# A change to a kernel

A Trainium2 kernel in raw Bass. Each change is traced through the code before it is run; then its result is given, and at the end why.

## The inputs

From the reference program:

~~~python
D_MODEL = 1024
BATCH = 1
SEQ = 512
DEPTH = 2
GRID_W = 64
Q_BLOCK = 128
N_BRANCHES = 4
BRANCH_WIDTH = 256
A_Q_HEADS = 4
A_KV_HEADS = 2
A_HEAD_DIM = 64
ROPE_THETA = 10000.0
SSM_HEADS = 4
SSM_HEAD_DIM = 64
SSM_GROUPS = 2
SSM_STATE = 128
SSM_CONV = 5
SSM_CHUNK = 128
DIFF_HEADS = 4
DIFF_QK_DIM = 32
DIFF_V_DIM = 64
REL_BUCKETS = 32
REL_MAX_DIST = 128
SGU_GROUPS = 4
SGU_GROUP_DIM = 64
SGU_CHUNK = 128
N_EXPERTS = 16
EC_CAPACITY = 2
D_FF_EXPERT = 1024
PLE_DIM = 256
EPS = 1e-6
IN_SIZES = (
    A_Q_HEADS * A_HEAD_DIM, A_KV_HEADS * A_HEAD_DIM, A_KV_HEADS * A_HEAD_DIM,
    SSM_HEADS * SSM_HEAD_DIM, SSM_HEADS * SSM_HEAD_DIM,
    SSM_GROUPS * SSM_STATE, SSM_GROUPS * SSM_STATE, SSM_HEADS, SSM_HEADS,
    DIFF_HEADS * 2 * DIFF_QK_DIM, DIFF_HEADS * 2 * DIFF_QK_DIM, DIFF_HEADS * DIFF_V_DIM,
    2 * SGU_GROUPS * SGU_GROUP_DIM,
)
IN_WIDTH = sum(IN_SIZES)
CONV_CH = SSM_HEADS * SSM_HEAD_DIM + 2 * SSM_GROUPS * SSM_STATE
HEAD_DIM = 64
BLOCK = 128
def setup_inputs(seed=0):
    out = dict(first_inputs(seed))
    for name, value in second_inputs(seed + 1).items():
        if name != "x":
            out[name + "_2"] = value
    return out
def setup_inputs(seed=0):
    import zlib
    import numpy as np
    out = dict(_drawn_inputs(seed))
    spreads = {}
    factors = {'g_qnorm': 8.0,
     'g_knorm': 8.0,
     'd_skip': 3.976,
     'g_sgu': 2.807,
     'b_spatial': 2.767,
     'g_ple': 4.825,
     'norm_g_2': 8.0,
     'b_ada_2': 6.608,
     'sinks_2': 64.0,
     'w_br_a_2': 2.898,
     'w_br_b_2': 2.775}
    for name, (base, spread) in spreads.items():
        noise = np.random.default_rng([zlib.crc32(name.encode()), seed]).standard_normal(out[name].shape)
        drawn = base * np.exp(spread * noise) if base else spread * noise
        out[name] = __import__('jax').numpy.asarray(drawn.astype(out[name].dtype))
    for name, factor in factors.items():
        out[name] = (out[name] * factor).astype(out[name].dtype)
    return out
~~~

## The kernel

This version passes the check below. Parts that the changes do not touch are left out, as marked.

~~~python
# ... lines 1 to 4 stand in the diff
from concourse import mybir
F32 = mybir.dt.float32
F32R = mybir.dt.float32r
ACT = mybir.ActivationFunctionType
ALU = mybir.AluOpType
AX_X = mybir.AxisListType.X
P = 128
S = 512
NT = S // P
D = 1024
KD = D // P
# ... lines 16 to 45 left out
        self.bank = 0
# ... lines 47 to 55 left out
        self.counts, self.name, self.value = {}, None, 0
    def add(self, name):
        self.name = name
        self.value = self.counts[name] = self.counts.get(name, 0) + 1
        return 1
def mixer_kernel(nc, a, out):
    with ExitStack() as ctx:
# ... lines 63 to 66 left out
        X = sb("residual", [P, NT, D])
# ... lines 68 to 80 left out
        Zr = sb("projected", [P, NT * IN1])
# ... lines 82 to 88 left out
        R = sb("branches", [P, 7680])
        work_at = (nc.sbuf_base + 31) // 32 * 32
        T = sb("work", [P, 6144])
# ... lines 92 to 96 left out
        PS = ctx.enter_context(nc.psum_tensor("ps", [P, 8, 512], F32))
# ... lines 98 to 104 left out
        swap, twice, twice_swap, minus_tri, minus_ones = (consts[:, (7 + i) * P + 65:(8 + i) * P + 65] for i in range(5))
        cos_T, sin_T = rope_T[:, 0, :], rope_T[:, 1, :]
# ... lines 107 to 114 left out
        x_saved = nc.dram_tensor("residual_scratch", (S, D), F32, kind="Internal").ap()
# ... lines 116 to 119 left out
        def load_constants():
# ... lines 121 to 123 left out
            with nc.Block() as block:
                @block.sync
                def _(e):
                    e.dma_start(rel, a["rel_bias"]).then_inc(s["inputs_loaded"], 16)
                    e.dma_start(onehot, a["c_onehot"]).then_inc(s["inputs_loaded"], 16)
                    e.dma_start(X[:, :, :], a["x"][0, :, :].rearrange("(t p) d -> p t d", p=P)).then_inc(s["landed_0"], 16)
                    e.dma_start(consts[:, :], a["c_mats"]).then_inc(s["landed_0"], 16)
                    e.wait_ge(s["stage_b"], 2)
                    e.dma_start(bias_rows.rearrange("h (b n) -> h b n", b=2), rows).then_inc(s["stored"], 16)
                    e.wait_ge(s["stored"], 16)
                    e.wait_ge(s["landed_0"], 32)
                @block.tensor
                def _(e):
                    e.wait_ge(s["inputs_loaded"], 32)
                    for c in range(2):
                        e.matmul(PS[0:4, c, :], rel, onehot[:, c * 512:(c + 1) * 512], start=True, stop=True).then_inc(s["stage_c"], 1)
                @block.scalar
                def _(e):
                    for c in range(2):
                        e.wait_ge(s["stage_c"], c + 1)
                        e.activation(rows[:, c, :], PS[0:4, c, :], ACT.Copy).then_inc(s["stage_b"], 1)
# ... lines 145 to 152 left out
        turned = T[:, 1024:3072].rearrange("p (b n) -> p b n", b=4)
        def turn_to_float32(e, s, n, scale_col=None, bias_col=None):
            for j in range(n):
# ... lines 156 to 158 left out
                dst, src = turned[:, j % 4, :], PS[:, j % 4, :]
# ... lines 160 to 180 left out
        def exact_products(e, dst, t, slot, kh, width, halves=2):
# ... lines 182 to 188 left out
        def norm_stage(loads, scale_col, bias_col=None, experts_of=None, save=False, slabs=None, ple=None):
# ... lines 190 to 192 left out
            with nc.Block() as block:
                @block.sync
                def _(e):
# ... lines 196 to 213 left out
                def _(e):
# ... lines 215 to 239 left out
                def _(e):
# ... lines 241 to 264 left out
                def _(e):
                    if ple is not None:
                        e.wait_ge(slot_loaded[2], EXPERT_LOADS + 32)
                        for t in range(NT):
                            for k in range(2):
                                e.matmul(PS[:, 4 + t, :], p_T[:, k, t * P:(t + 1) * P], ple_side[:, k, :], start=k == 0, stop=k == 1)
                    e.wait_ge(s["scaled_by_scalar"], 2)
                    e.wait_ge(s["scaled_by_vector"], 2)
                    turn_tensor(e, s, [[U[:, t, k * P:(k + 1) * P] for t in range(NT)] for k in range(KD)], free="lo_ready" if bias_col is None else "turned_taken_scalar")
# ... lines 274 to 549 left out
                        e.wait_ge(s["dense_ready"], step_of_tile(o) + 1)
# ... lines 551 to 650 left out
                def _(e):
                    e.memset(x_pad[:, :, 0:2], 0.0).then_inc(s["pool_ready"], 1)
                    e.memset(x_pad[:, :, 514:516], 0.0).then_inc(s["pool_ready"], 1)
                    for i, (d, t) in enumerate(pairs):
                        v = decay[:, d, t, :, :]
                        e.wait_ge(s["stage_h"], i + 1)
                        e.tensor_tensor(v, v, delta[:, t, 4 * d:4 * d + 4].unsqueeze(2).to_broadcast([P, 4, P]), ALU.mult).then_inc(s["stage_done"], 1)
                        if d:
                            both = decay[:, 0, t, :, :]
                            e.wait_ge(s["stage_done"], i + 1)
                            e.tensor_tensor(both, both, v, ALU.add).then_inc(s["pool_ready"], 1)
                    e.wait_ge(s["xc_ready"], 6)
                    for t in range(NT):
                        e.wait_ge(s["turned_taken_scalar"], t + 1)
                        e.tensor_tensor(h4(Y[:, t, :]), h4(tok[:, t, 0:256]), spread_h(dskip), ALU.mult).then_inc(s["pool_ready"], 1)
# ... lines 666 to 668 left out
                    def inner(ins):
                        ins.then_inc(s["vector_step"], st.add("vector_step"))
# ... lines 671 to 839 left out
                    e.scalar_tensor_tensor(ada[:, 8:16], ada[:, 8:16], 1.0, g_ada, ALU.add, ALU.mult).then_inc(s["merged_ready"], 1)
        def embedding_stage(l):
# ... lines 842 to 844 left out
            with nc.Block() as block:
                @block.sync
                def _(e):
                    signals.zero_other(e)
                    for kh in range(2):
                        if kh:
                            e.wait_ge(s["lo_ready"], 1)
                        land(e, s, kh, a["w_ple_gate"][l, kh * 512:(kh + 1) * 512, 512:1024], 512)
                        if not kh:
                            e.dma_start(ple_side[:, :, :], ple_side_w(l, 1)).then_inc(s["side_landed"], 16)
                @block.tensor
                def _(e):
# ... lines 857 to 872 left out
                def _(e):
# ... lines 874 to 889 left out
                def _(e):
# ... lines 891 to 921 left out
        def load_expert_weights(e, l, i2, u):
            mat, half, kh = u % 12 // 4, u // 2 % 2, u % 2
# ... lines 924 to 929 left out
        def route_stage(l):
# ... lines 931 to 938 left out
            with nc.Block() as block:
                @block.sync
                def _(e):
                    signals.zero_other(e)
                    e.wait_ge(s["product_ready"], 1)
                    for v in range(6, 8):
                        load_expert_weights(e, l, 0, v)
                @block.tensor
                def _(e):
# ... lines 948 to 965 left out
                def _(e):
                    e.wait_ge(s["product_ready"], 1)
                    e.activation(scores_T, PS[0:N_EXP, 3, :], ACT.Copy).then_inc(s["product_taken"], 1)
                    e.wait_ge(s["max_ready"], 1)
                    e.activation(aff, aff, ACT.Exp).then_inc(s["exp_done"], 1)
                    e.wait_ge(s["stage_d"], 1)
                    e.activation(aff_T, PS[0:N_EXP, 1, :], ACT.Copy).then_inc(s["stage_e"], 1)
                @block.gpsimd
                def _(e):
                    e.memset(ones_row, 1.0).then_inc(s["pool_ready"], 1)
                @block.vector
                def _(e):
# ... lines 978 to 1013 left out
        def expert_stage(l, gain_col):
# ... lines 1015 to 1020 left out
            with nc.Block() as block:
                @block.sync
                def _(e):
                    signals.zero_other(e)
                    for u in range(8, 24):
                        e.wait_ge(s["weights_free"], u - 7)
                        load_expert_weights(e, l, 0, u)
                    with e.Fori(1, n_pairs // 2) as i2:
                        for u in range(24):
                            e.wait_ge(s["weights_free"], i2 * 24 + (u - 7))
                            load_expert_weights(e, l, i2, u)
                    for kh in range(2):
                        e.wait_ge(s["weights_free"], 12 * n_pairs - (7 - kh))
                        e.dma_start(landing[:, kh, :].rearrange("p (k n) -> p k n", k=4), a["w_ple_gate"][l, kh * 512:(kh + 1) * 512, 0:512].rearrange("(k p) n -> p k n", p=P)).then_inc(slot_loaded[kh], 16)
                    e.wait_ge(s["weights_free"], 12 * n_pairs - 5)
                    e.dma_start(p_T, a["p"][l, :, :, :]).then_inc(slot_loaded[2], 16)
                    e.dma_start(ple_side[:, :, :], ple_side_w(l, 0)).then_inc(slot_loaded[2], 16)
                @block.tensor
                def _(e):
# ... lines 1040 to 1046 left out
                    def pair(i2, par, last):
# ... lines 1048 to 1054 left out
                        def products(v):
                            mat, half, kh = v // 4, (v // 2) % 2, v % 2
# ... lines 1057 to 1083 left out
                        for q in range(8):
                            t, half = q // 2, q % 2
# ... lines 1086 to 1098 left out
                def _(e):
                    with e.Fori(0, n_pairs) as i:
                        e.wait_ge(s["rotated"], i + 1)
                        e.activation(spread[:, :], PS[:, 4, :], ACT.Copy).then_inc(s["output_ready"], 1)
                        e.wait_ge(s["weights_free"], i * 12 + 4)
                        e.activation(sig2, PS[:, 0:2, :], ACT.Sigmoid).then_inc(s["stage_c"], 1)
                        e.wait_ge(s["stage_e"], i * 2 + 1)
                        e.activation(hid_T[:, 0:512], PS[:, 6, :], ACT.Copy).then_inc(s["stage_f"], 1)
                        e.wait_ge(s["weights_free"], i * 12 + 12)
                        e.wait_ge(s["pool_ready"], i + 1)
                        e.activation(result_hi[:, :, :], PS[:, 4:6, :], ACT.Copy, scale=slot_weight).then_inc(s["output_taken"], 1)
                @block.vector
                def _(e):
# ... lines 1112 to 1116 left out
                    def pair(i, last):
                        e.wait_ge(s["rotated"], i + 1)
# ... lines 1119 to 1134 left out
                        for q in range(8):
                            t, half = q // 2, q % 2
# ... lines 1137 to 1146 left out
        def layer2_stage(l):
            s = signals.stage()
            Xf = X[:, :, :].rearrange("p t d -> p (t d)")
            def tiles(ap, n):
                return ap.rearrange("p (c n) -> p c n", c=n)
            cq_T, ck_T, cv = tiles(Zr[:, 0:2048], 4), tiles(Zr[:, 2048:4096], 4), tiles(Zr[:, 4096:6144], NT)
            aq_T, ak_T, av = cq_T, ck_T, cv
            bq_T, bk_T, bv = tiles(Xf[:, 0:2048], 4), Xf[:, 2048:2560], tiles(Xf[:, 2560:3072], NT)
# ... lines 1155 to 1161 stand in the diff
            sg = tiles(T[:, 5120:6144], 2)
            Pr, Sl, PT = tiles(T[:, 0:2048], 4), tiles(T[:, 2048:4096], 4), tiles(T[:, 4096:5120], 2)
            row_out, tmp_out = T[:, 0:1024], T[:, 1024:1536].rearrange("p (b n) -> p b n", b=2)
# ... lines 1165 to 1169 left out
            steps, ready, silus = [], {}, []
# ... lines 1171 to 1174 left out
            def step(kind, taker, gives=None, **kw):
                taken = counted("dense_scalar" if taker == "S" else "dense_vector")
                if kind == "silu":
                    kw["sigmoid"] = counted("dense_scalar")[1]
                    kw["n"] = len(silus)
                    kw["before"] = silus[-2] if len(silus) >= 2 else None
                    silus.append(taken[1])
                steps.append(dict(kind=kind, taken=taken, by=taker, **kw))
                if kind in ("rope", "dup_add"):
                    taken = counted("rotated")
# ... lines 1185 to 1192 stand in the diff
            def copy_pair(name, first, dst, by, scale=1.0):
                q = weights(name)
                for h in range(2):
                    step("copy", by[h], (name, first + h), slab=q, half=h, dst=dst[:, first + h, :], rows=P, scale=scale)
            def silu(k, q, h):
                step("silu", "V", ("silu", k), slab=q, half=h, dst=BRT2[:, k, :], rows=P)
            def token_quarter(name, half, dst, by):
# ... lines 1200 to 1207 stand in the diff
            copy_pair("cq", 0, cq_T, "SV", 0.125)
            copy_pair("ck", 0, ck_T, "VS")
            token_quarter("cv", 0, cv, "VV")
# ... lines 1211 to 1228 left out
            dots = [(t, h) for t in range(1, NT) for h in range(4)]
# ... lines 1230 to 1255 left out
            q = weights("bg3")
            silu(7, q, 0)
            dot(10)
# ... lines 1259 to 1265 stand in the diff
            spent, part = 0, 0
            for i, st in enumerate(steps):
# ... lines 1268 to 1275 left out
            place("weigh", 7)
            stick_free = len(steps)
            for p in range(0, 4, 2):
# ... lines 1279 to 1289 stand in the diff
            q = weights("ag3")
            silu(3, q, 0)
            a_dense = list(range(stick_free, len(steps)))
# ... lines 1293 to 1305 left out
            first_of, last_of = {}, {}
            for i, st in enumerate(steps):
                if "slab" in st:
# ... lines 1309 to 1323 stand in the diff
                for i in woven[n * 16 // 20:(n + 1) * 16 // 20]:
                    place("dense", i)
                place("attend", j)
# ... lines 1327 to 1335 left out
            assert r == len(rounds) and order.index(("rounds", r - 1)) < order.index(("attend", 16))
            def await_tile(e, key):
                e.wait_ge(s[ready[key][0]], ready[key][1])
# ... lines 1339 to 1347 stand in the diff
                return slice(at[kb] + (q0 - kb) * P, at[kb] + (NT - kb) * P)
            def await_bank(e, i):
                if i is not None:
                    e.wait_ge(s[steps[i]["taken"][0]], steps[i]["taken"][1])
# ... lines 1352 to 1356 left out
                return (jobs[j]["t"] + 1 - jobs[j]["k0"]) * P
            with nc.Block() as block:
# ... lines 1359 to 1369 stand in the diff
                            for g in (2 * lag, 2 * lag + 1):
                                if g >= 2:
                                    e.wait_ge(s["side_ready"], g - 1)
                                e.dma_start(side[:, g % 2, :, :], a["w_sides_2"][l, g, :, :, :]).then_inc(side_landed[g % 2], 16)
                        if q == slabs - 4:
                            e.wait_ge(s["output_taken"], 8)
                            e.dma_start(X[:, :, :], x_saved.rearrange("(t p) d -> p t d", p=P)).then_inc(s["x_loaded"], 16)
                            e.dma_start(row_out, gate_saved[l, :].partition_broadcast(P)).then_inc(s["x_loaded"], 16)
                @block.tensor
                def _(e):
                    def products(dst, lhs, rhs, ks):
                        for k in ks:
                            for m in range(3):
                                ins = e.matmul(dst, lhs(k, m), rhs(k, m), start=k == 0 and m == 0, stop=k == KD - 1 and m == 2)
                        return ins
# ... lines 1385 to 1390 stand in the diff
                                e.wait_ge(s["slab_lo"], st["slab"])
                            w_hi, w_lo = ring_hi[:, st["slab"] % 3, :], ring_lo[:, st["slab"] % 3, :]
                        if "needs" in st:
                            await_tile(e, st["needs"])
# ... lines 1395 to 1397 left out
                            ins = products(PS[0:st["rows"], b, :], lambda k, m: (lo if m == 1 else hi)[:, k, :], lambda k, m: (T_lo if m == 2 else T_hi)[:, k, :], range(KD))
                        elif kind == "tok":
# ... lines 1400 to 1407 stand in the diff
                            for t in range(NT):
                                ins = e.matmul(PS[:, b, 4 * t:4 * t + 4], ikw[64:68, t * P:(t + 1) * P], ident[64:68, 64:68], start=True, stop=True)
                        elif kind == "turn_bv":
                            for t in range(NT):
                                ins = e.transpose(PS[:, b, t * P:(t + 1) * P], bv_T[:, t * P:(t + 1) * P], ident)
                        elif kind == "dots":
                            t, h = st["t"], st["h"]
                            r0 = 64 * (h % 2)
                            await_tile(e, ("iq", h // 2, "rotated"))
                            await_tile(e, ("ik", 0, "rotated"))
                            ins = e.matmul(PS[:, b, 0:(t + 1) * P], iq_T[r0:r0 + 64, h // 2, t * P:(t + 1) * P], ik_T[r0:r0 + 64, 0:(t + 1) * P], start=True, stop=True)
                        elif kind == "out":
                            hi, lo = k_cols(w_hi, slice(0, 256)), k_cols(w_lo, slice(0, 256))
                            c = slice(st["t"] * P, (st["t"] + 1) * P)
                            for ks in (range(KD - 1), range(KD - 1, KD)):
                                if st["i"] == 0:
                                    e.wait_ge(s["merged_ready"], ks[-1] + 1)
                                ins = products(PS[:, b, 0:256], lambda k, m: (merged2_lo if m == 2 else merged2_hi)[:, k, c], lambda k, m: (lo if m == 1 else hi)[:, k, :], ks)
                        ins.then_inc(s["dense_ready"], 1)
# ... lines 1427 to 1438 left out
                    def logits(h):
                        p, r0 = h // 2, 64 * (h % 2)
                        await_tile(e, ("cq", p))
                        await_tile(e, ("ck", p))
# ... lines 1443 to 1465 left out
                    def attend(j):
# ... lines 1467 to 1488 left out
                        def logits(x):
                            job = jobs[x]
                            t, k0 = job["t"], job["k0"]
                            if t == 0:
                                await_tile(e, job["q"] + ("rotated",))
                                await_tile(e, job["k"] + ("rotated",))
                            if x:
                                e.wait_ge(s["logits_taken"], 2 * x)
# ... lines 1497 to 1508 left out
                    for what, n in order:
# ... lines 1510 to 1516 left out
                                weigh(n - 1)
                        elif what == "weigh":
                            weigh(n)
                        elif what == "attend":
                            attend(n)
                @block.scalar
                def _(e):
                    st_ = Tally()
                    evicted, last = set(), -1
                    def to_hi(q):
# ... lines 1527 to 1534 left out
                    def dense(i):
# ... lines 1536 to 1538 left out
                    def evict(i):
                        if i < 0 or i in evicted:
                            return
                        evicted.add(i)
                        st = steps[i]
# ... lines 1544 to 1550 stand in the diff
                            e.activation(st["dst"], PS[:, b, 0:256], ACT.Copy).then_inc(s["dense_scalar"], 1)
                        elif kind == "turn_bv":
                            e.activation(bv, PS[:, b, :].rearrange("p (t n) -> p t n", t=NT), ACT.Copy).then_inc(s["dense_scalar"], 1)
                        elif kind == "silu":
                            if st["before"] is not None:
                                e.wait_ge(s["dense_vector"], st["before"])
# ... lines 1557 to 1573 left out
                    def front(h):
# ... lines 1575 to 1582 left out
                        e.activation(v, z, ACT.Abs).then_inc(s["scalar_step"], st_.add("scalar_step"))
                        e.wait_ge(s[st_.name], st_.value)
                        e.activation(v, v, ACT.Exp, scale=-1.0).then_inc(s["scalar_step"], st_.add("scalar_step"))
                        e.wait_ge(s[st_.name], st_.value)
# ... lines 1587 to 1590 left out
                    def attend(j):
# ... lines 1592 to 1630 left out
                def _(e):
                    st_ = Tally()
# ... lines 1633 to 1636 left out
                    def merged_to_lo(c):
                        e.wait_ge(s["merged_hi"], c + 1)
                        e.scalar_tensor_tensor(merged2_lo[:, c, :], merged2[:, c, :], 0.5, merged2_hi[:, c, :].bitcast(F32), ALU.mult, ALU.subtract).then_inc(s["merged_ready"], 1)
                    def inner(ins):
                        ins.then_inc(s["vector_step"], st_.add("vector_step"))
                    def dense(i):
# ... lines 1643 to 1645 left out
                    def evict(i):
                        if i < 0 or i in evicted:
                            return
                        evicted.add(i)
                        st = steps[i]
# ... lines 1651 to 1658 stand in the diff
                            else:
                                e.tensor_scalar(st["dst"], PS[0:st["rows"], b, :], st["scale"], None, ALU.mult).then_inc(s["dense_vector"], 1)
                        elif kind == "tok":
                            e.tensor_copy(st["dst"], PS[:, b, 0:256]).then_inc(s["dense_vector"], 1)
# ... lines 1663 to 1685 stand in the diff
                            t, h, j = st["t"], st["h"], st["j"]
                            n = (t + 1) * P
                            e.wait_ge(s["dense_scalar"], st["taken"][1])
# ... lines 1689 to 1698 left out
                        elif kind == "gate":
                            g, n, c = st["g"], st["n"], st["c"]
                            e.wait_ge(s["dense_scalar"], st["taken"][1])
# ... lines 1702 to 1714 left out
                        elif kind == "out":
                            t, c = st["t"], slice((st["i"] // 4) * 256, (st["i"] // 4 + 1) * 256)
                            if st["i"] == 0:
                                e.wait_ge(s["x_loaded"], 32)
                            e.tensor_tensor(tmp_out[:, i % 2, :], PS[:, b, 0:256], row_out[:, c], ALU.mult).then_inc(s["dense_vector"], 1)
                            e.wait_ge(s["dense_vector"], st["taken"][1])
# ... lines 1721 to 1734 left out
                    def attend(j):
# ... lines 1736 to 1784 left out
                    def pick(r):
                        t, first = rounds[r]
                        v = keep[t]
                        for _r in range(2):
                            e.wait_ge(s[st_.name], st_.value)
                            inner(e.max(top, v))
                            e.wait_ge(s[st_.name], st_.value)
                            inner(e.match_replace(v, top, v, TAKEN))
                        if first + 2 == P // 8:
                            e.wait_ge(s[st_.name], st_.value)
# ... lines 1795 to 1814 left out
                    e.wait_ge(s[st_.name], st_.value)
# ... lines 1816 to 1818 left out
        def late_stage(l):
# ... lines 1820 to 1825 left out
            QK, Pr, PT, sg = tiles(T[:, 0:2048], 4), tiles(T[:, 2048:4096], 4), tiles(T[:, 4096:5120], 2), tiles(T[:, 5120:6144], 2)
            side = rope_T[:, :, :].rearrange("p c (k n) -> p c k n", k=2)
# ... lines 1828 to 1833 stand in the diff
            q_ssq, q_var, q_root, q_rstd = (small[:, 32 * i:32 * i + 24] for i in range(4))
            lam_init, lam_dots, lam_exp, lam = small[:, 128:130], small[:, 130:132], small[:, 132:134], small[:, 134:135]
# ... lines 1836 to 1841 left out
            steps, ready, order = [], {}, []
            counts = {"dense_scalar": 0, "dense_vector": 0}
            def step(kind, by, gives=None, **kw):
                name = "dense_scalar" if by == "S" else "dense_vector"
                counts[name] += 1
                steps.append(dict(kind=kind, taken=(name, counts[name]), by=by, **kw))
                if gives is not None:
                    ready[gives] = steps[-1]["taken"]
                order.append(("dense", len(steps) - 1))
            def place(what, n=0):
                order.append((what, n))
            def turn(gives, col, dst, by, after=None):
                step("turn", by, gives, srcs=[Z[:, t, col:col + P] for t in range(NT)], dst=dst, after=after)
            branch_of = late_branch
            def gate(g):
                step("gate", "S", None, g=g, n=branch_of[g // 8], c=g % 8, slab=g // 2, half=g % 2)
# ... lines 1858 to 1879 left out
            place("qk_scale", 2)
            gate(4)
            step("turn", "S", ("wst",), srcs=[ws[:, g, :] for g in range(4)], dst=wst[:, :, :], after=("stored", 96))
# ... lines 1883 to 1892 stand in the diff
                step("spatial", "V", ("spatial", g), g=g)
            place("lam_b")
            gate(6)
# ... lines 1896 to 1916 left out
            first_of, last_of = {}, {}
# ... lines 1918 to 1924 left out
            J = len(jobs)
            def per_unit(x):
                return 2 * (x + 1) if x < 8 else 16 + x - 7
            def await_tile(e, key):
                e.wait_ge(s[ready[key][0]], ready[key][1])
            def k_cols(v, c):
                return v.rearrange("p (k n) -> p k n", k=KD)[:, :, c]
            with nc.Block() as block:
                @block.sync
                def _(e):
# ... lines 1935 to 1941 left out
                    e.dma_start(rope, a["c_rope"].rearrange("c (t p) n -> p c t n", p=P)).then_inc(s["inputs_loaded"], 16)
# ... lines 1943 to 1949 left out
                    load_side(1)
                    for h in range(4):
# ... lines 1952 to 1960 stand in the diff
                            e.wait_ge(s["side_ready"], 2 * (q - 2))
                            load_side(q - 1)
                @block.tensor
                def _(e):
# ... lines 1965 to 1969 left out
                    def dense(i):
                        st = steps[i]
                        kind, b = st["kind"], i % 2
                        if i >= 2:
                            e.wait_ge(s[steps[i - 2]["taken"][0]], steps[i - 2]["taken"][1])
                        if "slab" in st:
                            e.wait_ge(s["slab_lo"], st["slab"] + 1)
# ... lines 1977 to 1983 left out
                        elif kind == "spatial":
                            g = st["g"]
                            e.wait_ge(s["stage_g"], NT)
                            await_tile(e, ("wst",))
# ... lines 1988 to 1990 left out
                        else:
                            c = slice(st["t"] * P, (st["t"] + 1) * P)
                            for ks in (range(KD - 1), range(KD - 1, KD)):
                                if st["i"] == 0:
                                    e.wait_ge(s["merged_ready"], ks[-1] + 1)
                                ins = products(PS[:, b, 0:256], lambda k, m: (merged_lo if m == 2 else merged_hi)[:, k, c], lambda k, m: (lo if m == 1 else hi)[:, k, :], ks)
                        ins.then_inc(s["dense_ready"], 1)
# ... lines 1998 to 2011 left out
                    def attend(j):
# ... lines 2013 to 2070 left out
                def _(e):
                    st_ = Tally()
# ... lines 2073 to 2101 left out
                    def dense(i):
# ... lines 2103 to 2105 left out
                    def attend(j):
# ... lines 2107 to 2163 left out
                def _(e):
                    st_ = Tally()
                    evicted, last = set(), -1
                    def inner(ins):
                        ins.then_inc(s["vector_step"], st_.add("vector_step"))
# ... lines 2169 to 2173 left out
                    def merged_to_lo(c):
                        e.wait_ge(s["merged_hi"], c + 1)
                        e.scalar_tensor_tensor(merged_lo[:, c, :], sums[:, c, :], 0.5, merged_hi[:, c, :].bitcast(F32), ALU.mult, ALU.subtract).then_inc(s["merged_ready"], 1)
                    def evict(i):
# ... lines 2178 to 2182 left out
                        if kind == "gate":
                            g, c = st["g"], st["c"]
                            v = sg[:, g % 2, :]
                            e.wait_ge(s["dense_scalar"], st["taken"][1])
# ... lines 2187 to 2205 left out
                        e.wait_ge(s["dense_ready"], i + 1)
                        if kind == "turn":
                            e.tensor_copy(st["dst"], PS[:, b, :]).then_inc(s["dense_vector"], 1)
                        elif kind == "spatial":
                            g = st["g"]
# ... lines 2211 to 2220 stand in the diff
                        evict(i - 1)
                    def attend(j):
# ... lines 2223 to 2257 left out
                                e.scalar_tensor_tensor(wide[(u + m) % 4], PS[:, 2 + m, :], 32 ** -0.5, bias_tiles[:, h, 384 - P * t:896 - P * t], ALU.mult, ALU.add).then_inc(s["logits_taken"], 1)
# ... lines 2259 to 2361 left out
        def row_norm_stage(gain_name, store):
# ... lines 2363 to 2366 left out
            with nc.Block() as block:
                @block.sync
                def _(e):
                    signals.zero_other(e)
                    e.dma_start(gain, a[gain_name].partition_broadcast(P)).then_inc(s["inputs_loaded"], 16)
                    if not store:
                        e.dma_start(rope_T[:, :, :], a["c_rope_T"]).then_inc(s["side_landed"], 16)
                        e.wait_ge(s["side_landed"], 16)
                    if store:
                        for t in range(NT):
                            e.wait_ge(s["stage_a"], t + 1)
                            e.dma_start(out[0, t * P:(t + 1) * P, :], X[:, t, :]).then_inc(s["stored"], 16)
                        e.wait_ge(s["stored"], 16 * NT)
                @block.scalar
                def _(e):
                    st = Tally()
                    for t in range(NT):
                        if t:
                            e.wait_ge(s[st.name], st.value)
                        e.activation(junk, X[:, t, :], ACT.Square, accum_out=ssq[:, t:t + 1]).then_inc(s["scalar_step"], st.add("scalar_step"))
                    e.wait_ge(s["var_ready"], 1)
                    e.activation(root, var, ACT.Sqrt).then_inc(s["root_ready"], 1)
                @block.vector
                def _(e):
                    e.wait_ge(s["scalar_step"], NT)
                    e.tensor_scalar(var, ssq, 1.0 / D, EPS, ALU.mult, ALU.add).then_inc(s["var_ready"], 1)
                    e.wait_ge(s["root_ready"], 1)
                    e.reciprocal(rstd, root).then_inc(s["rstd_ready"], 1)
                    e.wait_ge(s["rstd_ready"], 1)
                    e.wait_ge(s["inputs_loaded"], 16)
                    for t in range(NT):
                        e.scalar_tensor_tensor(X[:, t, :], X[:, t, :], rstd[:, t:t + 1], gain, ALU.mult, ALU.mult).then_inc(s["stage_a"], 1)
                    e.wait_ge(s["stage_a"], NT)
        def clear_stage():
            s = signals.stage()
            with nc.Block() as block:
                @block.sync
                def _(e):
                    signals.zero_other(e)
# ... lines 2406 to 2430 left out
def shape_constants():
# ... lines 2432 to 2435 left out
    swap = (i[:, None] == other[None, :]).astype(np.float32)
# ... lines 2437 to 2445 left out
    rows, cols = np.floor(pos / 64), pos % 64
    (c0, s0), (c1, s1) = table(rows.astype(np.float32), 32), table(cols.astype(np.float32), 32)
    c2, s2 = table(pos, 64)
    rope = np.stack([np.concatenate([c0, c1], 1), np.concatenate([s0, s1], 1)]).astype(np.float32)
# ... lines 2450 to 2462 left out
def kernel(**inputs):
# ... lines 2464 to 2476 left out
    def by_rank(v, axis, start, groups, ranks):
        lead, tail = v.shape[:axis], v.shape[axis + 1:]
        n = groups * ranks * 64
        index = (slice(None),) * axis
        cut = v[index + (slice(start, start + n),)].reshape(lead + (groups, ranks, 64) + tail)
        turned = _np.swapaxes(cut, axis, axis + 1).reshape(lead + (n,) + tail)
# ... lines 2483 to 2518 left out
    for name, value in laid.items():
# ... lines 2520 to 2526 left out
~~~

## The check

Each version is built for the chip and then run in the instruction-level simulator with its race detector on. The run must end, and the outputs must be finite and agree with the reference within bounds. A version can fail by a data race, a semaphore race, a deadlock, NaN or inf, wrong values, a read of memory that it has not written, or a refusal by the build. The simulator fills memory that was never written with NaN and refuses most reads of bytes that still belong to an earlier tile. The race detector takes semaphore waits and drains, with what follows from them, as order. Queue order serves between TensorE's matmuls and transposes, except in the row-tile case below; on another engine it does not order a compute instruction's write after an earlier compute instruction's read, whatever the distance. It also counts as data races, when nothing orders them, two engines on one PSUM bank and 32-partition quadrant, reads included; two matmuls from different row tiles of one tiling mode into one bank and quadrant; and two Pool instructions in which different Q7 cores both read or both write the same 16 partitions, the cores being counted from each operand's start partition. A wait on an engine's compute instruction covers its earlier compute instructions. Most reads of SBUF or PSUM bytes last written under another tensor's name are refused, padding included.

## Change 1, to the kernel above

~~~diff
--- before.py
+++ after.py
@@ -1,4 +1,5 @@
 from contextlib import ExitStack
+import itertools
 import math
 import numpy as np
 import concourse.bass as bass
@@ -1155,7 +1156,8 @@
             iq_T, ik_T = tiles(R[:, 6144:7168], 2), R[:, 7168:7680]
             side = R[:, 6144:7168].rearrange("p (b k n) -> p b k n", b=2, k=4)
             keep = {1: Xf[:, 3072:3328], 2: Zr[:, 10240:10624], 3: Zr[:, 10624:11136]}
-            ikw, bv_T, rot = Zr[:, 6144:6656], Zr[:, 6656:7168], Zr[:, 7168:7680]
+            ikw, bv_T, rot = Zr[:, 6144:6656], Zr[:, 6656:7168], [Zr[:, 7168:7680], Xf[:, 3584:4096]]
+            dup_rot = Zr[:, 10624:11136]
             th = tiles(Zr[:, 7680:8704], 2)
             ln, wt = tiles(T[:, 0:2560], 2), tiles(T[:, 2560:5120], 2)
             relu = tiles(T[:, 5120:6144], 2)
@@ -1185,8 +1187,9 @@
                     steps[-1]["rotated"] = taken[1]
                 if gives is not None:
                     ready[gives] = taken
+                    given_at[gives] = len(steps) - 1
                 return len(steps) - 1
-            slab_cols = []
+            given_at, slab_cols = {}, []
             def weights(cols):
                 slab_cols.append(cols)
                 return len(slab_cols) - 1
@@ -1200,8 +1203,11 @@
                 q = weights(name)
                 for t in range(NT):
                     step("tok", by[t % 2], (name, half, t), slab=q, t=t, dst=dst[:, t, half * 256:(half + 1) * 256])
+            ropes = []
             def rope(name, k, tile):
                 step("rope", "V", (name, k, "rotated"), tile=tile, needs=(name, k))
+                steps[-1].update(turn=len(ropes), index=len(steps) - 1)
+                ropes.append(steps[-1])
             order = []
             def place(what, n):
                 order.append((what, n))
@@ -1259,7 +1265,7 @@
             dot(11)
             rope("bq", 3, bq_T[:, 3, :])
             silu(0, q, 1)
-            cost = {"rope": 9, "dup": 9, "dup_add": 9, "dots": 6, "turn_iw": 3, "turn_bv": 4}
+            cost = {"rope": 0, "dup": 9, "dup_add": 9, "dots": 6, "turn_iw": 3, "turn_bv": 4}
             total = sum(cost.get(st["kind"], 33) for st in steps[4:])
             head = total / 8
             stops = [(h * head + at, what, h) for h in range(8) for at, what in ((0, "logits"), (0, "front"), (67, "logs"), (150, "sums"), (167, "subtract"), (200, "back"))]
@@ -1279,11 +1285,11 @@
                 copy_pair("aq", p, aq_T, "SV")
             for p in range(0, 4, 2):
                 copy_pair("ak", p, ak_T, "SV")
-            for p in range(4):
-                rope("aq", p, aq_T[:, p, :])
-                rope("ak", p, ak_T[:, p, :])
-            token_quarter("av", 0, av, "SS")
-            token_quarter("av", 1, av, "SS")
+            for half in range(2):
+                q = weights("av")
+                for t in range(NT):
+                    step("tok", "S", ("av", half, t), slab=q, t=t, dst=av[:, t, half * 256:(half + 1) * 256])
+                    rope("ak" if t % 2 else "aq", 2 * half + t // 2, (ak_T if t % 2 else aq_T)[:, 2 * half + t // 2, :])
             q = weights("ag")
             silu(1, q, 0)
             silu(2, q, 1)
@@ -1309,15 +1315,20 @@
                     first_of.setdefault(st["slab"], i)
                     last_of[st["slab"]] = i
             starts = {i: q for q, i in first_of.items()}
+            rope_after = [max(given_at[st["needs"]], ropes[n - 2]["index"] + 1 if n >= 2 else 0) for n, st in enumerate(ropes)]
             jobs = [dict(q=("bq", r), k=("bk", 0), qt=bq_T[:, r, :], kt=bk_T, v=bv, c0=0, t=t, k0=max(t - 1, 0), bias=neg_lt_ge if t else neg_ge, sinks=(r, 4 + r), tile=4 + r, vs=[("bv",)])
                     for r in range(4) for t in range(NT)]
             jobs += [dict(q=("aq", p), k=("ak", p), qt=aq_T[:, p, :], kt=ak_T[:, p, :], v=av, c0=P * p, t=t, k0=0, bias=keep[t] if t else neg_ge, sinks=None, tile=p,
                           vs=[("av", p // 2, kb) for kb in range(t + 1)]) for p in range(4) for t in range(NT)]
             J = len(jobs)
-            for j in range(16):
-                for i in a_dense[j * len(a_dense) // 16:(j + 1) * len(a_dense) // 16]:
-                    place("dense", i)
-                place("attend", j)
+            spent, j = 0, 0
+            each = sum(dict(cost, tok=18).get(steps[i]["kind"], 33) for i in a_dense) / 16
+            for i in a_dense:
+                place("dense", i)
+                spent += dict(cost, tok=18).get(steps[i]["kind"], 33)
+                while j < 16 and spent > (j + 0.5) * each:
+                    place("attend", j)
+                    j += 1
             woven = gate_at[0:16]
             for j in range(16, J + 4):
                 n = j - 16
@@ -1339,9 +1350,14 @@
             at = {0: 0, 1: 512, 3: 896, 2: 1024}
             flat = PS[:, :, :].rearrange("p b n -> p (b n)")
             z_ps = flat[:, 1024:2304]
+            made = list(itertools.accumulate(int(st["kind"] != "rope") for st in steps))
             bank_of, bank_before, in_bank = [], [], {}
-            for i in range(len(steps)):
-                bank_of.append((0, 1, 5, 6)[i % 4] if i < stick_free else i % 2)
+            for i, st in enumerate(steps):
+                if st["kind"] == "rope":
+                    bank_of.append(None)
+                    bank_before.append(None)
+                    continue
+                bank_of.append((0, 1, 5, 6)[made[i] % 4] if i < stick_free else made[i] % 2)
                 bank_before.append(in_bank.get(bank_of[i]))
                 in_bank[bank_of[i]] = i
             def cols(kb, q0):
@@ -1359,11 +1375,22 @@
                 @block.sync
                 def _(e):
                     signals.zero_other(e)
+                    turned = 0
+                    def turn(n):
+                        st = ropes[n]
+                        await_tile(e, st["needs"])
+                        if n >= 2:
+                            e.wait_ge(s["rotated"], ropes[n - 2]["rotated"])
+                        for r in range(0, P, 32):
+                            e.dma_start(rot[n % 2][r:r + 32, :], st["tile"][r ^ 32:(r ^ 32) + 32, :]).then_inc(s[f"landed_{n % 2}"], 16)
                     for q in range(slabs):
+                        while q >= 3 and turned < len(ropes) and rope_after[turned] < last_of[q - 3]:
+                            turn(turned)
+                            turned += 1
                         if q == 3:
                             e.dma_start(sink_row, a["sinks_2"][l, :].partition_broadcast(P)).then_inc(s["inputs_loaded"], 16)
                         if q >= 3:
-                            e.wait_ge(s["dense_ready"], last_of[q - 3] + 1)
+                            e.wait_ge(s["dense_ready"], made[last_of[q - 3]])
                             e.dma_start(ring_land[:, q % 3, :], a["w_slabs_2"][l, q, :, :]).then_inc(landed[q % 3], 16)
                         lag = q - 2 - first_gate_slab
                         if 0 <= lag < 12:
@@ -1385,6 +1412,8 @@
                     def dense(i):
                         st = steps[i]
                         kind, b = st["kind"], bank_of[i]
+                        if kind == "rope":
+                            return
                         await_bank(e, bank_before[i])
                         if "slab" in st:
                             if st["slab"]:
@@ -1400,8 +1429,6 @@
                             hi, lo = k_cols(w_hi, slice(0, 256)), k_cols(w_lo, slice(0, 256))
                             c = slice(st["t"] * P, (st["t"] + 1) * P)
                             ins = products(PS[:, b, 0:256], lambda k, m: (T_lo if m == 2 else T_hi)[:, k, c], lambda k, m: (lo if m == 1 else hi)[:, k, :], range(KD))
-                        elif kind == "rope":
-                            ins = e.matmul(PS[:, b, :], swap, st["tile"], start=True, stop=True)
                         elif kind in ("dup", "dup_add"):
                             ins = e.matmul(PS[:, b, :], (twice if kind == "dup" else twice_swap)[0:64, :], ikw[0:64, :], start=True, stop=True)
                         elif kind == "turn_iw":
@@ -1544,7 +1571,7 @@
                         kind, b = st["kind"], bank_of[i]
                         if kind not in ("silu", "gate") and st["by"] != "S":
                             return
-                        e.wait_ge(s["dense_ready"], i + 1)
+                        e.wait_ge(s["dense_ready"], made[i])
                         if kind == "copy":
                             e.activation(st["dst"], PS[0:st["rows"], b, :], ACT.Copy, scale=st["scale"]).then_inc(s["dense_scalar"], 1)
                         elif kind == "tok":
@@ -1651,8 +1678,17 @@
                         kind, b = st["kind"], bank_of[i]
                         if kind not in ("dots", "gate") and st["by"] != "V":
                             return
+                        if kind == "rope":
+                            tile, turned = st["tile"], rot[st["turn"] % 2]
+                            e.wait_ge(s[f"landed_{st['turn'] % 2}"], 64 * (st["turn"] // 2 + 1))
+                            e.tensor_tensor(turned, turned, sin_T, ALU.mult).then_inc(s["dense_vector"], 1)
+                            inner(e.tensor_tensor(tile, tile, cos_T, ALU.mult))
+                            e.wait_ge(s[st_.name], st_.value)
+                            e.wait_ge(s["dense_vector"], st["taken"][1])
+                            e.tensor_tensor(tile, tile, turned, ALU.add).then_inc(s["rotated"], 1)
+                            return
                         bank = PS[:, b, :]
-                        e.wait_ge(s["dense_ready"], i + 1)
+                        e.wait_ge(s["dense_ready"], made[i])
                         if kind == "copy":
                             if st["scale"] == 1.0:
                                 e.tensor_copy(st["dst"], PS[0:st["rows"], b, :]).then_inc(s["dense_vector"], 1)
@@ -1663,23 +1699,12 @@
                         elif kind == "silu":
                             e.wait_ge(s["dense_scalar"], st["sigmoid"])
                             e.scalar_tensor_tensor(st["dst"], th[:, st["n"] % 2, :], 1.0, bank, ALU.add, ALU.mult).then_inc(s["dense_vector"], 1)
-                        elif kind == "rope":
-                            tile = st["tile"]
-                            if st["rotated"] > 1:
-                                e.wait_ge(s["rotated"], st["rotated"] - 1)
-                            e.tensor_tensor(rot, bank, sin_T, ALU.mult).then_inc(s["dense_vector"], 1)
-                            inner(e.tensor_tensor(tile, tile, cos_T, ALU.mult))
-                            e.wait_ge(s[st_.name], st_.value)
-                            e.wait_ge(s["dense_vector"], st["taken"][1])
-                            e.tensor_tensor(tile, tile, rot, ALU.add).then_inc(s["rotated"], 1)
                         elif kind == "dup":
                             e.tensor_tensor(ik_T, bank, cos_T, ALU.mult).then_inc(s["dense_vector"], 1)
                         elif kind == "dup_add":
-                            if st["rotated"] > 1:
-                                e.wait_ge(s["rotated"], st["rotated"] - 1)
-                            e.tensor_tensor(rot, bank, sin_T, ALU.mult).then_inc(s["dense_vector"], 1)
+                            e.tensor_tensor(dup_rot, bank, sin_T, ALU.mult).then_inc(s["dense_vector"], 1)
                             e.wait_ge(s["dense_vector"], st["taken"][1])
-                            e.tensor_tensor(ik_T, ik_T, rot, ALU.add).then_inc(s["rotated"], 1)
+                            e.tensor_tensor(ik_T, ik_T, dup_rot, ALU.add).then_inc(s["rotated"], 1)
                         elif kind == "turn_iw":
                             e.tensor_scalar(small[:, 8:24], PS[:, b, 0:16], 4 ** -0.5 * 64 ** -0.5, None, ALU.mult).then_inc(s["dense_vector"], 1)
                         elif kind == "dots":
@@ -1828,6 +1853,7 @@
             wide = [Z[:, t, 1024:1536] for t in range(NT)]
             qk_gain, sq, rope, turn_tmp = tiles(T[:, 2048:2432], 6), T[:, 2432:2816], T[:, 2816:3328].rearrange("p (c t n) -> p c t n", c=2, t=NT), T[:, 3328:3712]
             ws, wst = tiles(T[:, 4096:4608], 4), tiles(T[:, 4608:5120], 4)
+            residual = [R[:, 4096 + D * t:4096 + D * (t + 1)] for t in range(3)] + [T[:, 0:D]]
             junk, sgu_gain = Z[:, 0, 512:768], Z[:, 1, 512:768]
             lam_v, lam_p = tiles(Z[:, 2, 512:640], 4), tiles(Z[:, 2, 640:704], 2)
             diff_gain, diff_sq = small[:, 512:576], Z[:, :, 1024:1280]
@@ -1883,10 +1909,10 @@
             place("gelu_var")
             place("qk_scale", 3)
             place("gelu_rstd")
+            gate(5)
             turn(("q", 0), A_QK, QK[:, 0, :], "S", after=("stage_a", NT))
             turn(("k", 0), A_QK + 256, QK[:, 2, :], "V")
             turn(("q", 1), A_QK + P, QK[:, 1, :], "S")
-            gate(5)
             place("lam_a")
             place("attend", 0)
             for g in range(4):
@@ -1952,9 +1978,10 @@
                         src = skew[h:h + 1, 0:P * 1024].rearrange("a (p c) -> (a p) c", p=P)[:, 127:127 + 896]
                         e.dma_start(bias_tiles[:, h, :], src).then_inc(s["side_landed"], 16)
                     for q in range(3, slabs):
-                        if q == 19:
-                            e.wait_ge(s["merged_ready"], KD)
-                            e.dma_start(X[:, :, :], x_saved.rearrange("(t p) d -> p t d", p=P)).then_inc(s["x_loaded"], 16)
+                        if q == 17:
+                            e.wait_ge(s["logits_taken"], 2 * (J - 8))
+                            for t in range(NT):
+                                e.dma_start(residual[t], x_saved[t * P:(t + 1) * P, :]).then_inc(s["x_loaded"], 16)
                         e.wait_ge(s["dense_ready"], last_of[q - 3] + 1)
                         load_slab(q)
                         if q <= 16:
@@ -2211,10 +2238,10 @@
                             u = Z[:, :, D_UV + g * 64:D_UV + (g + 1) * 64]
                             e.scalar_tensor_tensor(u, PS[:, b, 0:256].rearrange("p (t n) -> p t n", t=NT), bs[:, g:g + 1], u, ALU.add, ALU.mult).then_inc(s["dense_vector"], 1)
                         else:
-                            d = X[:, st["t"], (st["i"] // 4) * 256:(st["i"] // 4 + 1) * 256]
+                            cols = slice((st["i"] // 4) * 256, (st["i"] // 4 + 1) * 256)
                             if st["i"] == 0:
-                                e.wait_ge(s["x_loaded"], 16)
-                            e.tensor_tensor(d, d, PS[:, b, 0:256], ALU.add).then_inc(s["dense_vector"], 1)
+                                e.wait_ge(s["x_loaded"], 16 * NT)
+                            e.tensor_tensor(X[:, st["t"], cols], residual[st["t"]][:, cols], PS[:, b, 0:256], ALU.add).then_inc(s["dense_vector"], 1)
                     def dense(i):
                         if i in starts and starts[i] + 1 < slabs:
                             to_lo(starts[i] + 1)
~~~

### Trace

1. Hunks in order.
 - `import itertools`.
 - layer2: `rot` becomes two buffers, `Zr[:, 7168:7680]` and `Xf[:, 3584:4096]`; `dup_rot = Zr[:, 10624:11136]`, the columns of `keep[3]`.
 - `given_at` records the step index of each key; `rope` records `turn` and `index`.
 - `cost["rope"]` becomes 0.
 - The av quarters interleave with the aq/ak ropes.
 - `rope_after` is added, and a-dense steps and attends 0..15 are placed by cost.
 - `made` counts non-rope steps; ropes get no bank.
 - Sync issues four 32-partition DMAs per rope on `landed_0/1`, and the slab wait uses `made`.
 - Tensor, scalar and vector: rope returns early on the tensor queue, waits use `made[i]`, and a new vector rope path appears.
 - late: `residual` in `R[:, 4096:7168]` and `T[:, 0:1024]`; `gate(5)` moves; the load moves to q == 17 with four DMAs; the output step reads `residual` and writes X.

2. `made` and banks. `made` is an inclusive count, so a non-rope step i has `made[i]` equal to its 1-based `dense_ready` value. The tensor queue increments once per non-rope step, after the early return. Waits `made[i]` and `made[last_of[q-3]]` agree with that, since ropes carry no `slab`. Banks: `made[i] % 4` over consecutive non-rope steps rotates, and `bank_before` follows the actual previous tenant. At the `stick_free` boundary the set shrinks to banks 0 and 1 with `in_bank` still tracked. The tensor's `await_bank` waits on that tenant's `taken`, so the reuse closes.

3. Do counts on `dense_vector` and `rotated` still match? `step("rope","V")` counts one `dense_vector` and one `rotated`. The new vector code increments `dense_vector` on the sin multiply, `vector_step` through `inner`, and `rotated` on the add. The order of vector evictions is unchanged provided the vector visits every step in order; the rope path sits inside `evict`. `evict` is shown to skip by kind and `by`, with rope falling in V. The counts close.

4. Legality of the DMA swap. `st["tile"][r ^ 32:(r ^ 32) + 32, :]` with r = 0, 32, 64, 96 reads 32, 0, 96, 64. The destination is 32 partitions by 512 columns. The old path multiplied by `swap`, whose definition is `(i[:, None] == other[None, :])`, with `other` left out. `sin_T` is applied afterwards, as before, so signs live in `sin_T`. Is `other` i ^ 32? `c2, s2 = table(pos, 64)` indicates head width 64, so half is 32, and `swap` as a 0/1 permutation with a head of 64 is consistent with partner i ^ 32. The `dup_add` path still uses `twice_swap`.

5. Exactness and dtype. The tile of `aq_T` is in Zr, `bq_T` in Xf, `iq_T` in R, and `rot` in Zr or Xf. If the tiles are F32 and F32R views, a DMA from sync needs the same dtype. `rot` slices Zr or Xf, and X is the F32 residual. iq tiles come from R and the DMA destination from Zr or Xf; R's dtype is on a left-out line (`R = sb("branches", [P, 7680])` passes the same default form as X and Zr). They agree.

6. Semaphore `landed_{n%2}`: increments are 4 x 16 = 64 per rope. The vector waits `64 * (turn//2 + 1)`. Rope n and n + 2 share a semaphore; does n + 2 issue only after n is consumed? `e.wait_ge(s["rotated"], ropes[n-2]["rotated"])` precedes, and that `rotated` follows the vector's wait on landed. So a full 64 lands before the next four start.
 Does the layer2 stage use `landed_0` for the weight slabs? The ring uses `landed[q % 3]`, a name whose definition is left out; elsewhere `slot_loaded` and `side_landed[g % 2]` are lists too. In `load_constants`, `s["landed_0"]` is a plain semaphore. If `landed` were `[s["landed_0"], ...]`, slabs would collide with turns.

7. Testing that. The layer2 line is `e.dma_start(ring_land[:, q % 3, :], ...).then_inc(landed[q % 3], 16)` beside `.then_inc(side_landed[g % 2], 16)`, while `s["side_landed"]` is also a stage name and `slot_loaded` is a persistent list. `landed` is therefore a list built in left-out lines (1165 to 1169 or 1352 to 1356, or earlier). Nothing printed ties it to `s["landed_k"]`, so the suspicion stays open and carries limited weight.

8. Source ordering. `turn(n)` awaits `st["needs"]`, which is `(name, k)`: the eviction that wrote the tile, on scalar or vector. The DMA read is then after the write. The vector's in-place `tile * cos` comes after the landed wait, so the DMA's read is over before the overwrite. Does the vector itself wait for the tile when the scalar wrote it? Landed follows sync's wait on it, so it is transitive. The sin multiply reads `turned` after landed. It reads and writes the same `turned`, elementwise in place. The final add waits both semaphores.

9. `rot[0]` reuse: n + 2's DMA overwrites `turned` after `rotated` of n, which is the last reader. Initially `Zr[:, 7168:7680]` was `rot` already. `rot[1] = Xf[:, 3584:4096]` is new: X columns 3584..4095. Printed users of Xf are `bq_T` 0:2048, `bk_T` 2048:2560, `bv` 2560:3072 and `keep[1]` 3072:3328. Other, left-out names could use 3328:4096. Prior readers of X: `x_saved` has to be stored from X before this stage; `bq_T` already overwrites X under the same premise.
 The restoring DMA at `q == slabs - 4` writes X whole, after `output_taken >= 8`. Are the ropes done by then? They precede attends that consume `rotated`, so yes for the attended ones, and the last rope feeds the p = 3 attend.

10. `dup_rot = Zr[:, 10624:11136]` equals `keep[3]`. `dup_add` writes it, then `ik_T` is added with it. `keep[3]` is written by the dots steps of t = 3. Each dots product on the tensor awaits `("ik", 0, "rotated")`, and this is the increment of the `dup_add` addition, the last reader of `dup_rot`. The vector dots eviction waits `dense_ready` of its product and so comes after. The removed wait on the previous `rotated` guarded `rot` reuse; `dup_rot` is used by one `dup_add` as long as there is one. Does `rotated` remain monotonic in meaning? Increments come from one engine in order; a wait for value v means v earlier increments, and vector completions are in FIFO order. Fine.

11. Vector reordering hazard: removed `rotated - 1` waits covered WAR on `rot`; now the DMA wait carries n - 2, and `turned` alternates. For n = 0 and 1 no earlier use exists in the stage. `dup_add` no longer shares `rot`. Closed.

12. Deadlock on the sync queue. Before issuing slab q (>= 3) sync runs each turn with `rope_after[n] < last_of[q-3]`. `rope_after[n] = max(given_at[needs], ropes[n-2].index + 1)`. So the source step lies before `last_of[q-3]`, as does rope n - 2. Waiting slab q already needs `made[last_of[q-3]]`.
 Can the turn's `await_tile` block for something needing slab q? Source step index < `last_of[q-3]`, which needs slabs up to q - 3 only. Its eviction by scalar or vector occurs in `dense(i)` as `evict(i-1)` or at the following step; `given_at < last_of[q-3]` means step `given_at + 1 <= last_of[q-3]` is dense work on a landed slab.
 But engines do `to_hi(starts[i]+1)` or `to_lo(starts[i]+1)` at slab starts, which waits for the next slab's landing: at the step starting slab q - 3 the wait is for slab q - 2, already issued. Good.

13. Does every rope turn get issued before its vector step? The vector's rope at index i blocks until the DMA. The last turn must be issued within the loop over `slabs`; no trailing loop exists. Rope n's index compares with its issue slab q: smallest q with `last_of[q-3] > rope_after[n]`. Slab q's loading must not be required before the turn's own waits are met: the turn is issued before slab q, after slab q - 1, and after waits for slab q - 1, `made[last_of[q-4]]`. `last_of[q-4] <= rope_after[n]`.
 Sync, before reaching it, waits for step `last_of[q-4]` products. With `rope_after[n] <= index` of rope n, these products do not depend on rope n unless through full banks: step index <= `rope_after` < rope index, since `ropes[n-2].index + 1 <= ropes[n-1].index < ropes[n].index` or equal to it. They precede the rope, so no cycle. The side loads at `lag`, waiting `side_ready` g - 1, concern gate steps; the side area is `R[:, 6144:7168]`, the gates come after the ropes, and 12 gate slabs follow.

14. Then `q` beyond: gate and out slabs after ag3 number at least 12 + 4, so all 8 aq/ak ropes meet some q < slabs. Last rope at av half 1, t = 3: `rope_after` is at rope 12's index + 1, which lies within the second av slab. That slab's `last_of` is its tok t = 3. Rope 14-th pattern: ropes follow toks 0..3; for the last rope (position 3), n - 2 is position 1, index + 1 is tok t = 2 < tok t = 3. So it issues before slab av1 + 3, once toks before are evicted.
 For position 2: n - 2 is position 0, +1 is tok 1. Same slab. For position 1: n - 2 is half 0's position 3, +1 is av1's tok 0. Position 0: half 0's position 2, +1 is half 0's tok 3 = `last_of[av0]`; strict `<` fails, so it issues with av1's group.

15. Does the vector rope at position 0 in av1 stall something sync's group needs? Sync first awaits slab av1 + 2 loading, needing `made[last_of[av0]]`. Then turns positions 0, 1, 2, 3 of av1: position 2 waits `rotated` of position 0, and position 0's vector rope waits its DMA, issued. The vector reaches position 0 after earlier ones. Vector work between includes attends placed in the order, such as attend j; attend needs aq p rotated for p's own jobs only from j = 16 on, and jobs 0..15 use b. `vs=[("av", ...)]` also start at 16. Vector attends need tensor attends, which need only b data. Does the vector need `to_lo(starts+1)` of a later slab? Starts of av1 requires av1 + 1, already issued. Start of ag requires ag + 1 = av1 + 2, issued before. All close.

16. Attend placement: each = sum/16; the final `spent` is 16 x each, so j up to 15.5 < 16 places j = 15 as 16 > 15.5. All 16 are placed. First attend 0 comes at spent > 0.5 each, after a dense step. The assertion `order.index(("rounds", r-1)) < order.index(("attend", 16))` concerns left-out rounds placed relative to attends; the woven loop starts at 16 and the left-out part 1327 to 1335 handles rounds. The key `("av", half, t)` keeps the name used by `vs`, and `by` "SS" equals "S".
 The rope's index in `order` places a dense rope on the tensor queue, which returns. Scalar's `evict` returns by `by`.

17. The cost change for ropes lowers `total`; `stops` are scaled by `head`, only an interleave. With costs of zero the loop adds nothing at a rope step. Stage-order dependence between place calls and steps could deadlock, but logits need cq and ck tiles, which for the first heads are among the first steps.

18. b ropes: `rope("bq", 3, ...)` follows dot(11), `silu(0,q,1)` follows. For a rope whose needed turn is issued at a later slab: by step 13 no cycle unless the vector blocks while scalar and tensor wait. Example: `rope_after` in the last index of slab x; issued before slab x + 4 instead, after sync's wait for `made[last_of[x]]` at slab x + 3. The vector rope stands between; the turn also needs sync to reach slab x + 4's loop iteration: slab x + 3 is issued after products of `last_of[x]`, all before or at `rope_after`. Then `turn` runs at once. No wait on x + 1.

19. late stage. `residual` 0..2 occupies `R[:, 4096:7168]`, `residual[3]` `T[:, 0:1024]`, which is `QK` tiles 0 and 1 (the q tiles). Loading waits `logits_taken >= 2*(J-8)`. `per_unit(x)` gives 2(x+1) for x < 8, then 16 + x - 7; total is 16 + J - 8 = J + 8. Is 2(J-8) the total? With J = 24, 2(J-8) is 2 x 16 = 32. J as 4 diff heads by 4 tiles = 16 units plus 8 gives 24.

20. `logits_taken` complete means all q reads of QK are finished on the tensor queue, since vector consumption follows the matmul. Is R[:, 4096:7168] free then? R holds 7680 columns of branches; in layer2 `BRT2`, `iq_T`, `ik_T` sit there. For the late stage lines 1820 to 1825 are left out, and other tenants such as bias tiles or merged rows are unseen. `Z`, `T`, `rope_T` and `small` hold the printed ones. If bias tiles lie there, the last `scalar_tensor_tensor` reading them is the very increment of `logits_taken`, which would be covered for the vector.

21. Output step: waits `x_loaded >= 64` = 16 x 4 on four DMAs all counted together, full count only. X is written fresh; prior readers of X in the stage: merged data may live in X. The old code loaded X after `merged_ready >= KD`, so X had earlier tenants that end by then. The new writer is the vector's output step, which comes after out products that waited `merged_ready` up to KD, seen through `dense_ready`; `merged_ready` is incremented by the vector's `merged_to_lo`, reading `sums` and `merged_hi`. So an X tenant that was free at `merged_ready >= KD` is also free here.

22. `gate(5)` moves before the q/k turns. Steps get banks `i % 2` and slab `g // 2`: gate(4) uses half 0 of slab 2, gate(5) half 1. It shifts `dense_scalar` counts consistently through `step`. `sg` parity by `g % 2`. With gate(5) earlier, slab 2's `last_of` comes sooner; no wait is removed. The turn with `after=("stage_a", NT)` stays ahead of attend 0.

23. Weighing. Counts, banks, landed values and the sync order all close. The riskiest accesses are `rot[1]` in X and the swap DMA; they close by `await_tile` plus the `rotated` wait. What remains open is the left-out tenancy of `Xf[:, 3584:4096]`, `R[:, 4096:7168]` and the identity of `landed`. No printed line breaks. The forecast is a pass, with a race as the leading alternative.

Verdict before the run: it passes the check (chance of passing: 70 in 100).

### Result

The version passed the check.

## Why change 1 passed

A near version failed with a semaphore race:

~~~text
SemaphoreRace: Pool (I-13680) drains, which waits for semaphore $137 landed_1_0 to reach 896, the software DGE's count for the DMAs it queued on it, but the semaphore is at 448 after being decremented or cleared without a dma_reset: on hardware Pool is still waiting (dma_reset the semaphore before clearing it).
~~~

From that version to this one (the hunks that bear on the fault; 2 others are left out):

~~~diff
--- before.py
+++ after.py
@@ -1315,4 +1316,5 @@
                     last_of[st["slab"]] = i
             starts = {i: q for q, i in first_of.items()}
+            rope_after = [max(given_at[st["needs"]], ropes[n - 2]["index"] + 1 if n >= 2 else 0) for n, st in enumerate(ropes)]
             jobs = [dict(q=("bq", r), k=("bk", 0), qt=bq_T[:, r, :], kt=bk_T, v=bv, c0=0, t=t, k0=max(t - 1, 0), bias=neg_lt_ge if t else neg_ge, sinks=(r, 4 + r), tile=4 + r, vs=[("bv",)])
                     for r in range(4) for t in range(NT)]
@@ -1374,5 +1376,16 @@
                 def _(e):
                     signals.zero_other(e)
+                    turned = 0
+                    def turn(n):
+                        st = ropes[n]
+                        await_tile(e, st["needs"])
+                        if n >= 2:
+                            e.wait_ge(s["rotated"], ropes[n - 2]["rotated"])
+                        for r in range(0, P, 32):
+                            e.dma_start(rot[n % 2][r:r + 32, :], st["tile"][r ^ 32:(r ^ 32) + 32, :]).then_inc(s[f"landed_{n % 2}"], 16)
                     for q in range(slabs):
+                        while q >= 3 and turned < len(ropes) and rope_after[turned] < last_of[q - 3]:
+                            turn(turned)
+                            turned += 1
                         if q == 3:
                             e.dma_start(sink_row, a["sinks_2"][l, :].partition_broadcast(P)).then_inc(s["inputs_loaded"], 16)
@@ -1534,12 +1547,4 @@
                         elif what == "attend":
                             attend(n)
-                @block.gpsimd
-                def _(e):
-                    for n, st in enumerate(ropes):
-                        await_tile(e, st["needs"])
-                        if n >= 2:
-                            e.wait_ge(s["rotated"], ropes[n - 2]["rotated"])
-                        for r in range(0, P, 32):
-                            e.dma_start(rot[n % 2][r:r + 32, :], st["tile"][r ^ 32:(r ^ 32) + 32, :]).then_inc(s[f"landed_{n % 2}"], 16)
                 @block.scalar
                 def _(e):
~~~

The riskiest access is the swap DMA, which fills `rot[n % 2]` while the vector engine consumes it. `await_tile(e, st["needs"])` puts each read after the tile's write, and `e.wait_ge(s["rotated"], ropes[n - 2]["rotated"])` puts each refill after the last reader. The four copies add 4 x 16 = 64, which `64 * (st["turn"] // 2 + 1)` expects.

What the near version got wrong is who issues the DMAs. Its `@block.gpsimd` block held the same four copies and waits. DMAs from GpSimd are software DGE, by the Trainium skill's DMA page. The message adds the deciding rule: such a semaphore must not be cleared without a `dma_reset`. Pool waits for 896 while the semaphore stands at 448. 448 is 7 x 64, seven turns, and 896 is twice that, so likely one use was cleared and a second counted on top; the message does not name the clearing instruction.

Here `turn(n)` issues from `@block.sync`, which is HWDGE, so Pool holds no software count for these copies. The move puts the turns in one queue with the slab loads, so `rope_after[turned] < last_of[q - 3]` must place each turn where its waits can be met before the next slab is needed. The passing run bears this out.

The trace in hindsight. Steps 6, 8 and 12 to 15 carried the pass: counts, order, and sync's place among the slabs. No step asked why sync rather than Pool issues the copies, which is the near version's fault.

Step 4 guessed `other`; step 5 R's dtype; step 12 the slab waits; steps 13 and 17 the placing; step 19 took J = 24, which is not printed.

In the simulator the pass answers the open tenancy doubts of steps 9 and 20. Step 7's doubt, whether `landed` shares a semaphore with the turns, is likely answered too: 448 is exactly 7 x 64, which leaves no room for slab increments on `landed_1`.

To carry over. When DMAs are moved to another issuing engine, check whether the queue is software or hardware DGE and whether their semaphore is later cleared, besides the data order. On an in-order queue shared with other loads, also check that each wait is met without the loads behind it.
